# A change to a kernel

A Trainium2 kernel in Tile. Each change is traced through the code before it is run; then its result is given, and at the end why.

## The inputs

From the reference program:

~~~python
D_MODEL = 1024
BATCH = 1
SEQ = 1024
DEPTH = 1
CHUNK = 64
Q_BLOCK = 128
SB_HEADS = 16
SB_HEAD_DIM = D_MODEL // SB_HEADS
SB_WIDTH = SB_HEADS * SB_HEAD_DIM
CONV_WIDTH = D_MODEL
CONV_K = 3
N_BRANCH = 2
FFN_HIDDEN = -(-8 * D_MODEL // (3 * 256)) * 256
IN_WIDTH = 3 * SB_WIDTH + 3 * CONV_WIDTH + N_BRANCH * D_MODEL
EPS = 1e-6
kernel_name = "stickbreak_shortconv_griffin_adaln_block"
_drawn_inputs = setup_inputs
def setup_inputs(seed: int = 0) -> dict:
    key = jax.random.key(seed)
    ks = jax.random.split(key, 18)
    f32 = jnp.float32
    def nrm(k, shape, fan_in):
        return jax.random.normal(k, shape, f32) * (fan_in ** -0.5)
    def gain(k, shape):
        return 1.0 + 0.02 * jax.random.normal(k, shape, f32)
    return {
        "x": jax.random.normal(ks[0], (BATCH, SEQ, D_MODEL), f32),
        "c": jax.random.normal(ks[1], (BATCH, D_MODEL), f32),
        "ada_w": nrm(ks[2], (DEPTH, D_MODEL, 6 * D_MODEL), D_MODEL),
        "ada_b": 0.02 * jax.random.normal(ks[3], (DEPTH, 6 * D_MODEL), f32),
        "ln1_g": gain(ks[4], (DEPTH, D_MODEL)),
        "w_in": nrm(ks[5], (DEPTH, D_MODEL, IN_WIDTH), D_MODEL),
        "q_norm_g": gain(ks[6], (DEPTH, SB_HEAD_DIM)),
        "k_norm_g": gain(ks[7], (DEPTH, SB_HEAD_DIM)),
        "conv_w": nrm(ks[8], (DEPTH, CONV_K, CONV_WIDTH), CONV_K),
        "w_branch_a": nrm(ks[9], (DEPTH, SB_WIDTH, D_MODEL), SB_WIDTH),
        "w_branch_b": nrm(ks[10], (DEPTH, CONV_WIDTH, D_MODEL), CONV_WIDTH),
        "w_out": nrm(ks[11], (DEPTH, D_MODEL, D_MODEL), D_MODEL),
        "ln2_g": gain(ks[12], (DEPTH, D_MODEL)),
        "w_ffn_gate": nrm(ks[13], (DEPTH, D_MODEL, FFN_HIDDEN), D_MODEL),
        "w_ffn_up": nrm(ks[14], (DEPTH, D_MODEL, FFN_HIDDEN), D_MODEL),
        "w_ffn_down": nrm(ks[15], (DEPTH, FFN_HIDDEN, D_MODEL), FFN_HIDDEN),
    }
def setup_inputs(seed=0):
    import zlib
    import numpy as np
    out = dict(_drawn_inputs(seed))
    spreads = {}
    factors = {'ln1_g': 2.738, 'q_norm_g': 8.0, 'k_norm_g': 8.0, 'ln2_g': 5.273}
    for name, (base, spread) in spreads.items():
        noise = np.random.default_rng([zlib.crc32(name.encode()), seed]).standard_normal(out[name].shape)
        drawn = base * np.exp(spread * noise) if base else spread * noise
        out[name] = __import__('jax').numpy.asarray(drawn.astype(out[name].dtype))
    for name, factor in factors.items():
        out[name] = (out[name] * factor).astype(out[name].dtype)
    return out
~~~

## The kernel

This version passes the check below. Parts that the changes do not touch are left out, as marked.

~~~python
from contextlib import ExitStack
import numpy as np
import concourse.bass as bass
import concourse.tile as tile
from concourse import mybir
from concourse.masks import make_identity
F32 = mybir.dt.float32
F32R = mybir.dt.float32r
AF = mybir.ActivationFunctionType
ALU = mybir.AluOpType
AX = mybir.AxisListType
PSUM = bass.MemoryType.PSUM
DRAM = bass.MemoryType.DRAM
P = 128
T = 1024
D = 1024
KT = D // P
H = 16
DH = 64
HID = 2816
SECS = (2, 4, 3, 5)
NH = HID // P
EPS = 1e-6
def block_kernel(tc, x, x_t, cols, ada_1, ada_2, ada_row, w_q, w_kv, w_v1, w_cg, w_a, w_b, w_o, w_g, w_u, w_d, out):
    nc = tc.nc
    st = ExitStack()
    const = st.enter_context(tc.tile_pool(name="const", bufs=1, reuse_waits="tile"))
    bigp = st.enter_context(tc.tile_pool(name="bigp", bufs=1, reuse_waits="tile"))
    drp = st.enter_context(tc.tile_pool(name="drp", bufs=1, space=DRAM))
    uid = [0]
    def nm(s):
        uid[0] += 1
        return f"{s}_{uid[0]}"
    def big():
        return bigp.tile([P, KT, 512], F32R, tag="big", bufs=4, name=nm("big"))
    wps = [None, 0]
    def open_w(name, n):
        es = ExitStack()
        wps[:] = [es.enter_context(tc.tile_pool(name=name, bufs=1, reuse_waits="tile")), n]
        return es
    def load_w(src):
        wp, bufs = wps
        raw = gw.tile([P, 1024], F32, tag="raw", bufs=GR, name=nm("raw"))
        nc.sync.dma_start(raw, src)
        hi = wp.tile([P, 1024], F32R, tag="whi", bufs=bufs, name=nm("whi"))
        lo = wp.tile([P, 1024], F32R, tag="wlo", bufs=bufs, name=nm("wlo"))
        nc.scalar.activation(hi, raw, AF.Copy)
        nc.vector.tensor_tensor(out=lo, in0=raw, in1=hi.bitcast(F32), op=ALU.subtract)
        return hi, lo
    d_q = [drp.tile([KT, P, T], F32, name=f"d_q{e}") for e in range(2)]
    d_k = [drp.tile([KT, P, T], F32, name=f"d_k{e}") for e in range(2)]
    d_v = [drp.tile([T + 1, n], F32, name=f"d_v{n}_{e}") for e, n in enumerate((512, 256, 256))]
    d_yb = [[drp.tile([P, KT, 512], F32, name=f"d_yb{e}{n}") for n in range(2)] for e in range(2)]
    d_ya = [drp.tile([P, KT, 512], F32, name=f"d_ya{n}") for n in range(2)]
    d_sga = drp.tile([KT, P, T], F32, name="d_sga")
    d_sgb = drp.tile([KT, P, T], F32, name="d_sgb")
    d_y = drp.tile([KT, P, T], F32, name="d_y")
    d_mb = drp.tile([KT, P, T], F32, name="d_mb")
    d_x1 = drp.tile([KT, P, T], F32, name="d_x1")
    d_t = {q: drp.tile([P, 2, 4, 512], F32, name=f"d_t{q}") for q in (6, 3, 5, 4)}
# ... lines 61 to 70 stand in the diff
    sel0 = const.tile([P, 30], F32, name="sel0")
    nc.vector.memset(sel0, 0.0)
    nc.vector.memset(sel0[:DH, 14:15], 1.0)
    nc.vector.memset(sel0[DH:, 15:16], 1.0)
    sel = const.tile([P, 30], F32R, name="sel")
    nc.scalar.activation(sel, sel0, AF.Copy)
    nhalf = const.tile([P, 8], F32, name="nhalf")
    nc.vector.memset(nhalf, -0.5)
    cst = const.tile([P, 98], F32, name="cst")
    nc.scalar.dma_start(cst, cols)
    ct, ln1, ln2 = cst[:, 0:8], cst[:, 8:16], cst[:, 16:24]
    acol = cst[:, 24:56].rearrange("p (m k) -> p m k", m=4)
    cw = cst[:, 56:80].rearrange("p (k t) -> p k t", k=8)
    qgc, kgc = cst[:, 80:81], cst[:, 81:82]
    gcol = cst[:, 82:98].rearrange("p (m k) -> p m k", m=2)
    nc.vector.tensor_scalar(out=qgc, in0=qgc, scalar1=0.125, scalar2=None, op0=ALU.mult)
    mod = const.tile([P, 4, 8], F32, name="mod")
    gmod = const.tile([P, 2, 8], F32, name="gmod")
    onec = const.tile([P, 1], F32, name="onec")
    nc.vector.memset(onec, 1.0)
# ... lines 91 to 96 stand in the diff
            r = pool.tile([P, 8], F32, tag="rs_r", bufs=3, name=nm("rs_r"))[:, :w]
# ... lines 98 to 107 stand in the diff
    def tt(eng, out, a, b, op):
        eng.tensor_tensor(out=out, in0=a, in1=b, op=op)
    psA = ExitStack()
    pps = psA.enter_context(tc.tile_pool(name="psA", bufs=1, space=PSUM, reuse_waits="tile"))
    def ps_pj():
        return pps.tile([P, 512], F32, tag="pj", bufs=6, name=nm("pj"))
    def ps_tr():
        return pps.tile([P, 512], F32, tag="tr", bufs=2, name=nm("tr"))
    md = ps_pj()
    GR, NG, GS, GS2 = 2, 2, 4, 3
    gws = ExitStack()
    gw = gws.enter_context(tc.tile_pool(name="wpl", bufs=1, reuse_waits="tile"))
    sw = open_w("wpa", 6)
    def in_order(i0):
        prev = {}
        for i in nc.cur_bb.bb.instructions[i0:]:
            if i.engine in prev:
                tc.add_manual_dep(i, prev[i.engine].name,
                                  mybir.DependencyInfo(mybir.DependencyClass.NoSync, mybir.DependencyReason.DATA),
                                  reason="in_order")
            prev[i.engine] = i
        return [prev[e] for e in prev if e in (nc.vector.engine, nc.scalar.engine)]
    sx = ExitStack()
    xp = sx.enter_context(tc.tile_pool(name="phx", bufs=1, side="right", reuse_waits="tile"))
    sa_ = ExitStack()
    adp = sa_.enter_context(tc.tile_pool(name="adp", bufs=1, side="right", reuse_waits="tile"))
    i0 = len(nc.cur_bb.bb.instructions)
    s1 = ExitStack()
    sp = s1.enter_context(tc.tile_pool(name="start", bufs=1, reuse_waits="tile"))
    xts = xp.tile([P, KT, T], F32, name="xts")
    def xt(k, n=None):
        ns = slice(0, T) if n is None else slice(n * 512, n * 512 + 512)
        return xts[:, k, ns]
    xqs = [bigp.tile([P, 4, D], F32, tag="big", bufs=4, name=nm("xq")) for n in range(2)]
    xq = [xqs[i // 4][:, i % 4, :] for i in range(8)]
    rs = sp.tile([P, T], F32, name="rs")
    cab = sp.tile([P, D], F32, name="cab")
    nc.scalar.dma_start(cab, ada_row[0:1, :].broadcast_to([P, D]))
    for i in range(8):
        nc.sync.dma_start(xq[i], x[i * P:(i + 1) * P, :])
    def load_x(k):
        nc.sync.dma_start(xt(k), x_t[k])
    wq = []
    MC0, MC = 3, 2
    ads = []
    def load_ada(e):
        ad = adp.tile([P, 2, D], F32, tag="ada", bufs=2, name=nm("ada")) if e % 3 < 2 else sp.tile(
            [P, 2, D], F32, tag="ada", bufs=1, name=nm("ada"))
        nc.sync.dma_start(ad, ada_1[e])
        ads.append(ad)
    def load_wq(qt):
        wp, bufs = wps
        raw = gw.tile([P, 1024], F32, tag="raw", bufs=GR, name=nm("raw"))
        nc.sync.dma_start(raw, w_kv[qt // 4, qt % 4])
        hi = wp.tile([P, 1024], F32R, tag="whi", bufs=bufs, name=nm("whi"))
        lo = wp.tile([P, 1024], F32R, tag="wlo", bufs=bufs, name=nm("wlo"))
        wraw.append(raw)
        wq.append((hi, lo))
    wraw = []
    def split_hi(k):
        cs = slice(k % 2 * 512, k % 2 * 512 + 512)
        nc.scalar.activation(wq[k // 2][0][:, cs], wraw[k // 2][:, cs], AF.Copy)
# ... lines 170 to 173 left out
    def split_w(q):
        hi, lo = wq[q]
        nc.scalar.activation(hi, wraw[q], AF.Copy)
# ... lines 177 to 186 left out
    a1 = const.tile([P, 8], F32, name="a1")
    def mod_sum(e):
# ... lines 189 to 192 left out
        nc.vector.tensor_tensor(out=mod[:, 0:2, e], in0=msum, in1=acol[:, 0:2, e], op=ALU.add)
        nc.vector.scalar_tensor_tensor(out=a1[:, e:e + 1], in0=mod[:, 1, e:e + 1], scalar=1.0,
# ... lines 195 to 199 left out
    for i in range(8):
# ... lines 201 to 205 left out
        if i % 4 == 3:
            rts.append(rstd_of(ss1[:, i - 3:i + 1], 1.0 / D, sp, 4, eng=nc.vector))
# ... lines 208 to 215 left out
        src = xt(k, *n)
        nc.vector.scalar_tensor_tensor(out=src, in0=src, scalar=a1[:, k:k + 1],
                                       in1=rsp[n[0]] if n else rs, op0=ALU.mult, op1=ALU.mult)
    def make_hi(k, n):
        src = xt(k, n)
        nc.scalar.activation(hh[n][:, k, :], src, AF.Identity, bias=mod[:, 0, k:k + 1])
    def make_lo(k, n):
        src = xt(k, n)
        nc.vector.scalar_tensor_tensor(out=hl[n][:, k, :], in0=src, scalar=mod[:, 0, k:k + 1],
                                       in1=hh[n][:, k, :].bitcast(F32), op0=ALU.add, op1=ALU.subtract)
    def mm_tok(ps, i, w, k0, k1, parts=(0, 1, 2)):
        n, t0 = i // 4, (i % 4) * P
        for k in range(k0, k1):
# ... lines 229 to 247 left out
    for n in range(2):
        nc.scalar.activation(rs[:, n * 512:(n + 1) * 512], rsp[n], AF.Copy)
# ... lines 250 to 256 left out
    def real(k, i0, i1):
        for parts in ((0,), (1,), (2,)):
            for i in range(i0, i1):
# ... lines 260 to 278 left out
    s1.close()
    sa_.close()
    s2 = ExitStack()
    ap = s2.enter_context(tc.tile_pool(name="pha", bufs=1, reuse_waits="tile"))
    s2b = ExitStack()
    mp = s2b.enter_context(tc.tile_pool(name="phm", bufs=1, side="right", reuse_waits="tile"))
    dsh = const.tile([P, 4], F32, name="dsh")
    def factors():
        tt(nc.vector, dsh, mod[:, 0, 4:8], mod[:, 0, 0:4], ALU.subtract)
        for j in range(4):
# ... lines 289 to 291 left out
            def parts(q, t):
                ts = mp.tile([P, 2, 512], F32R, tag="ts", bufs=3, name=nm("ts"))
                nc.scalar.activation(ts[:, 0], t, AF.Copy)
# ... lines 295 to 300 left out
            fac_of(b[0][0], mod[:, 0, j:j + 1], b[1][1], ALU.add)
            yield
            fac_of(b[1][0], mod[:, 0, 4 + j:5 + j], b[0][0], ALU.subtract)
# ... lines 304 to 311 left out
    def finish_k(ps, i, ch):
        sq = gw.tile([P, 512], F32, tag="wlo", bufs=GS, name=nm("qsq"))
        nc.scalar.activation(sq, ps, AF.Square)
        ss = ap.tile([P, 8], F32, tag="qss", bufs=3, name=nm("qss"))
        nc.vector.tensor_reduce(out=ss, in_=sq.rearrange("p (h d) -> p h d", d=DH), op=ALU.add, axis=AX.X)
# ... lines 317 to 332 left out
    def finish_v(ps, i):
# ... lines 334 to 336 left out
        else:
            nc.scalar.activation(vs, ps, AF.Copy)
# ... lines 339 to 348 left out
    ends = in_order(i0)
    for e in range(3):
        nc.scalar.dma_start(d_v[e][0:1], mk[0:1, :d_v[e].shape[1]])
    def more():
        with tc.issue_after(ends[0]), tc.issue_after(ends[1]):
            next(ml, None)
    for cc in (1, 2):
        w = wq[4:] if cc == 1 else [load_w(w_kv[cc, j]) for j in range(4)]
        for i in range(8):
# ... lines 358 to 361 left out
            tails.append(finish_k(ps, i, cc - 1))
# ... lines 363 to 370 left out
    ftx = ExitStack()
    ftp = ftx.enter_context(tc.tile_pool(name="phft", bufs=1, side="right", reuse_waits="tile"))
# ... lines 373 to 377 left out
    def g_raw(src):
        raw = gw.tile([P, 1024], F32, tag="raw", bufs=GR, name=nm("raw"))
        last_raw[0] = nc.sync.dma_start(raw, src)
        return raw
    last_raw = [None]
    split_at = [gw]
    def g_split(src):
        split_at.append(split_at.pop(0))
        hi, lo = (split_at[0].tile([P, 512], F32R, tag=t_, bufs=GS if split_at[0] is gw else GS2, name=nm(t_))
                  for t_ in ("whi", "wlo"))
        nc.scalar.activation(hi, src, AF.Copy)
# ... lines 389 to 391 left out
    def g_prod(w, q):
        ps = g_bank()
        half_prod(ps, w, *fac[q])
# ... lines 395 to 399 left out
    pre = {}
    def first_two(g):
        sec, j = gates[g]
        raw = g_raw(w_of(sec, j))
        return g_prod(g_split(raw[:, :512]), 0), g_prod(g_split(raw[:, 512:]), 1)
    for g in range(NG):
        pre[g] = first_two(g)
# ... lines 407 to 412 left out
    s2.close()
    sw.close()
    sg_ = ExitStack()
    gp = sg_.enter_context(tc.tile_pool(name="phg1", bufs=1, reuse_waits="tile"))
    split_at.append(gp)
# ... lines 418 to 423 left out
    def mods_later():
        csb, cab = g_big()[:, :D], gp.tile([P, D], F32, tag="tr", bufs=2, name=nm("cab"))
        nad = 0
        nc.scalar.dma_start(cab, ada_row[0:1, :].broadcast_to([P, D]))
# ... lines 428 to 430 left out
        for q, sec in enumerate(SECS):
            ms = gp.tile([P, 8], F32, tag="msum", bufs=2, name=nm("msum"))
            for k in range(KT):
                tag = ("uu", "sq", "uu", "sq", "tr")[nad % 5]
                ad = g_big()[:, :D] if tag == "uu" else gp.tile([P, D], F32, tag=tag, bufs=2, name=nm("ad"))
# ... lines 436 to 440 left out
            if sec in (3, 4):
                tt(nc.vector, mod[:, sec - 1], ms, acol[:, sec - 1], ALU.add)
# ... lines 443 to 453 left out
    def put_q(c, m, n):
        sq2, hl_ = (gp.tile([P, 2, 512], F32R, tag=t_, bufs=2, name=nm("gt")) for t_ in ("sq", "tr"))
# ... lines 456 to 459 left out
        nc.scalar.activation(sh, c, AF.Copy)
# ... lines 461 to 463 left out
        pmm.append((m, n, sh, sl))
    def sum_q(m, n, *sq):
        for t in sq:
            nc.tensor.matmul(ssq[n], sel[:, 14 - 2 * m:30 - 2 * m], t, start=(nss[n] == 0), stop=(nss[n] == 15))
            nss[n] += 1
    def end_q():
        ss = [g_tile()[:H] for n in range(2)]
        for n in range(2):
            nc.scalar.activation(ss[n], ssq[n], AF.Copy)
# ... lines 473 to 484 left out
    def put_u(c, m, n):
# ... lines 486 to 494 left out
        elif not uc.get(m):
            raise ValueError(m)
        y = g_tile()
        nc.scalar.activation(y, u[:, s + 2:s + 514], AF.Copy, scale=cw[:, m, 2:3])
# ... lines 499 to 507 left out
    for g, (sec, j) in enumerate(gates):
        raw, raw2 = raws
        p1, p2 = pre[g] if g in pre else (g_prod(g_split(raw[:, :512]), 0), g_prod(g_split(raw[:, 512:]), 1))
        a11, a12, a21, a22 = raw[:, :512], raw[:, 512:], raw2[:, :512], raw2[:, 512:]
        s1, s2_, s3, s4 = (gp.tile([P, 512], F32, tag=f"ws{q}", bufs=1, name=nm("ws")) for q in range(4))
        tt(nc.gpsimd, s3, a11, a21, ALU.subtract)
        tt(nc.gpsimd, s2_, a22, s3, ALU.subtract)
        tt(nc.gpsimd, s1, a21, a22, ALU.add)
        ws4 = nc.gpsimd.tensor_tensor(out=s4, in0=a12, in1=s2_, op=ALU.subtract)
        if g + 1 < len(gates):
            raws = two_raw(g + 1)
        c11, c21, c12, c22 = (gp.tile([P, 512], F32, tag=f"c{q}", bufs=2, name=nm("c")) for q in range(4))
        def put(c, m, n):
            if sec == 5:
                pend.append((c, m, n))
            elif sec > 2:
                nc.scalar.activation(c, c, AF.Sigmoid)
                nc.scalar.dma_start((d_sga, d_sgb)[sec - 3][m, :, n * 512:(n + 1) * 512], c)
            elif sec == 1:
                ccs[m, n] = c
            elif n == 1 and m >= 4:
                ccs["late"] = c
            else:
                put_u(c, m, n)
                if n == 0 and m >= 4:
                    put_u(ccs["late"], m, 1)
        def later():
# ... lines 535 to 538 left out
            elif g > 3 and not pmm:
                with tc.issue_after(ws4.ins):
                    next(eq, None)
        nc.scalar.activation(c11, p1, AF.Copy)
        p4 = g_prod(g_split(a22), 3) if g + 1 == len(gates) else None
        p6 = g_prod(g_split(s2_), 5)
        tt(nc.vector, c21, p6, c11, ALU.add)
        tt(nc.vector, c11, p2, c11, ALU.add)
        put(c11, j, 0)
        later()
        p5 = g_prod(g_split(s1), 4)
        tt(nc.vector, c12, p5, c21, ALU.add)
        p7 = g_prod(g_split(s3), 6)
# ... lines 552 to 554 left out
        tt(nc.vector, c21, p7, c21, ALU.add)
        p3 = g_prod(g_split(s4), 2)
        tt(nc.vector, c12, p3, c12, ALU.add)
        put(c12, j, 1)
        later()
        p4 = p4 or g_prod(g_split(a22), 3)
        tt(nc.vector, c21, p4, c21, ALU.add)
        later()
        put(c21, j + 4, 0)
# ... lines 564 to 574 left out
    psB = ExitStack()
    pps = psB.enter_context(tc.tile_pool(name="psB", bufs=1, space=PSUM, reuse_waits="tile"))
    fpool = ExitStack()
    fp = fpool.enter_context(tc.tile_pool(name="phf", bufs=1, reuse_waits="tile"))
    fqpool = ExitStack()
    ptp = fqpool.enter_context(tc.tile_pool(name="php", bufs=1, side="right", reuse_waits="tile"))
    fq = fqpool.enter_context(tc.tile_pool(name="phg", bufs=1, side="right", reuse_waits="tile"))
    s3 = ExitStack()
    bp = s3.enter_context(tc.tile_pool(name="phb", bufs=1, reuse_waits="tile"))
    NPT = 5
    pts = [ptp.tile([P, D], F32, name=f"pt{j}") for j in range(NPT)]
    def att_load(h):
        pr, e0 = h // 2, (h % 2) * DH
        sqt = bp.tile([P, T], F32R, tag="sq", bufs=2, name=nm("sqt"))
# ... lines 589 to 602 left out
    def att_dv(h):
# ... lines 604 to 608 left out
        nc.scalar.activation(vt[:, :, :DH], dv, AF.Copy)
# ... lines 610 to 615 left out
    def turn_vlast(e, vl):
# ... lines 617 to 619 left out
        nc.scalar.activation(vlast[:, 8 * e:8 * e + 8].rearrange("p h i -> p (h i)"), tr[:DH, :64], AF.Copy)
# ... lines 621 to 628 left out
    def att_scores(h, i):
        sqt, skh, skl = hd[h]
        n = (i + 1) * P
        off = D - n
# ... lines 633 to 643 left out
        rev = slice(D - 1, off - 1 if off else None, -1)
        nc.vector.tensor_tensor_scan(out=pt[:, rev], data0=pt[:, rev], data1=mk[:, rev], initial=1.0,
                                     op0=ALU.mult, op1=ALU.max)
        yield m / 512 * 0.43
    def att_trans(h, i):
        pt, off = ptof.pop((h, i)), D - (i + 1) * P
        for b0 in range(0, i + 1, 4):
# ... lines 651 to 661 left out
            nc.scalar.activation(th[:, :nb, c0:c0 + P], src, AF.Copy)
# ... lines 663 to 686 left out
    def attention():
        steps = [(h, i) for h in range(H) for i in (LAST if h == H - 1 else ORDER)]
        for s in range(len(steps) + DAV):
            if s < len(steps):
                h, i = steps[s]
                if s % 8 == (0 if h else 3) and h + 1 < H:
                    with tc.issue_after(lastld[0].ins):
# ... lines 694 to 696 left out
                if s == 54:
                    with tc.issue_after(lastld[0].ins):
# ... lines 699 to 710 left out
    def load_ch(src):
        raw = g_raw(src)
        return g_split(raw[:, :512]), g_split(raw[:, 512:])
    def mm_ch(ps, w, ah, al, k0=0, k1=KT):
        for k in range(k0, k1):
# ... lines 716 to 720 left out
    def fillers():
        for e in range(2):
            w = []
            for j in range(2):
                with tc.issue_after(lastld[0].ins) if e else ExitStack():
                    raw = g_raw(w_v1[e, j])
                w += [g_split(raw[:, :512]), g_split(raw[:, 512:])]
            for i in range(8):
# ... lines 729 to 739 left out
                nc.scalar.activation(vs, ps, AF.Copy)
# ... lines 741 to 743 left out
        for m, n in [(m, n) for m in range(KT - 2) for n in range(2)] + [(m, n) for n in range(2) for m in (KT - 2, KT - 1)]:
# ... lines 745 to 757 left out
            nc.scalar.activation(yh, y, AF.Copy)
# ... lines 759 to 763 left out
        for n in range(2):
            yh.append(big())
            yl.append(big())
# ... lines 767 to 786 left out
    fl = fillers()
    ta = tf = 0.0
    ratio = (FILL - TAIL) / ATT
    def fill(to):
        nonlocal tf
        while tf < to:
            d_ = next(fl, None)
            if d_ is None:
                break
            tf += d_
    with tc.high_priority():
# ... lines 798 to 801 left out
        for j in range(HEAD):
            next(fl)
    at_ = attention()
    while True:
        with tc.high_priority():
            ca_ = next(at_, None)
        if ca_ is None:
            break
        ta += ca_
        with tc.issue_after(lastz[0].ins):
            fill(min(ta * ratio, FILL - TAIL))
    fill(FILL - TAIL)
    with tc.issue_after(lastav[0].ins):
        for _ in fl:
# ... lines 816 to 818 left out
    scp = ExitStack()
    cpa = scp.enter_context(tc.tile_pool(name="phca", bufs=1, side="right", reuse_waits="tile"))
    wo = []
    def split_wo(raw, pool, bufs, tags=("whi", "wlo", "whi", "wlo")):
        for c in range(2):
            hi = pool.tile([P, 512], F32R, tag=tags[2 * c], bufs=bufs, name=nm("whi"))
            lo = pool.tile([P, 512], F32R, tag=tags[2 * c + 1], bufs=bufs, name=nm("wlo"))
            src = raw[:, c * 512:(c + 1) * 512]
            nc.scalar.activation(hi, src, AF.Copy)
            tt(nc.vector, lo, src, hi.bitcast(F32), ALU.subtract)
            wo.append((hi, lo))
    slots = [("va", 1), ("vb", 1), ("skl", 2), ("sq", 2), ("skh", 2), ("vt", 2), ("skl", 2), ("sq", 2), ("skh", 2),
             ("ath", 3), ("atl", 3), ("ath", 3), ("atl", 3), ("ath", 3), ("atl", 3), ("vt", 2)]
    yah, yal = ([[None] * KT for n in range(2)] for e in range(2))
    for n in range(2):
        for k in range(KT):
            yr = fp.tile([P, 512], F32, tag="yr", bufs=2, name=nm("yr"))
            nc.sync.dma_start(yr, d_ya[n][:, k, :])
            tag, bufs = slots[n * KT + k]
            ya2 = bp.tile([P, 2, 512], F32R, tag=tag, bufs=bufs, name=nm("ya"))
            h_, l_ = ya2[:, 0], ya2[:, 1]
            nc.scalar.activation(h_, yr, AF.Copy)
            tt(nc.vector, l_, yr, h_.bitcast(F32), ALU.subtract)
            yah[n][k], yal[n][k] = h_, l_
    mh, mlo = [None] * 2, [None] * 2
    for m in range(KT):
        if m == KT - 1:
            split_wo(g_raw(w_o[0]), cpa, 1, ("c00", "c10", "c01", "c11"))
        w = load_ch(w_a[m])
        for n in range(2):
            sa = fp.tile([P, 512], F32, tag="sgi", bufs=2, name=nm("sgi"))
            nc.sync.dma_start(sa, d_sga[m, :, n * 512:(n + 1) * 512])
            mb = fp.tile([P, 512], F32, tag="st", bufs=3, name=nm("mb"))
            nc.sync.dma_start(mb, d_mb[m, :, n * 512:(n + 1) * 512])
            ps = ps_f()
            mm_ch(ps, w, yah[n], yal[n])
            nc.vector.tensor_tensor(out=sa, in0=ps, in1=sa, op=ALU.mult)
            nc.vector.tensor_tensor(out=sa, in0=sa, in1=mb, op=ALU.add)
            if m == 0:
                mh[n] = big()
                mlo[n] = big()
            nc.scalar.activation(mh[n][:, m, :], sa, AF.Copy)
            nc.vector.tensor_tensor(out=mlo[n][:, m, :], in0=sa, in1=mh[n][:, m, :].bitcast(F32), op=ALU.subtract)
    s3.close()
    fpool.close()
    gws.close()
    psB.close()
    psD = ExitStack()
    pps = psD.enter_context(tc.tile_pool(name="psD", bufs=1, space=PSUM, reuse_waits="tile"))
    sw = ExitStack()
    wp = sw.enter_context(tc.tile_pool(name="wpd", bufs=1, reuse_waits="tile"))
    s6 = ExitStack()
    dp = s6.enter_context(tc.tile_pool(name="phd", bufs=1, reuse_waits="tile"))
    s5 = ExitStack()
    hp = s5.enter_context(tc.tile_pool(name="phh", bufs=1, side="right", reuse_waits="tile"))
# ... lines 874 to 880 stand in the diff
        hi = wp.tile([P, 512], F32R, tag="whi", bufs=9, name=nm("whi"))
        lo = wp.tile([P, 512], F32R, tag="wlo", bufs=9, name=nm("wlo"))
        nc.scalar.activation(hi, src, AF.Copy)
        nc.vector.tensor_tensor(out=lo, in0=src, in1=hi.bitcast(F32), op=ALU.subtract)
        return hi, lo
    pend_split = []
    def split_next():
        hi, lo, src = pend_split.pop(0)
        nc.scalar.activation(hi, src, AF.Copy)
        tt(nc.vector, lo, src, hi.bitcast(F32), ALU.subtract)
    def plan_split(src, pool=None, bufs=9):
        pool = pool or wp
        hi = pool.tile([P, 512], F32R, tag="whi", bufs=bufs, name=nm("whi"))
        lo = pool.tile([P, 512], F32R, tag="wlo", bufs=bufs, name=nm("wlo"))
        pend_split.append((hi, lo, src))
        return hi, lo
    a2 = const.tile([P, 8], F32, name="a2")
    nc.vector.scalar_tensor_tensor(out=a2, in0=mod[:, 3, :], scalar=1.0, in1=ln2, op0=ALU.add, op1=ALU.mult)
    dsh2 = const.tile([P, 4], F32, name="dsh2")
    tt(nc.vector, dsh2, mod[:, 2, 4:8], mod[:, 2, 0:4], ALU.subtract)
    xb = [[hp.tile([P, 4, 512], F32, name=f"xb{e}{n}") for n in range(2)] for e in range(2)]
    acc = [None, None]
    def load_xi(m, n):
        xi = dp.tile([P, 512], F32, tag="xr", bufs=2, name=nm("xr"))
        nc.sync.dma_start(xi, x_t[m, :, n * 512:n * 512 + 512])
        return xi
    def wo_prod(m, n):
        ps = bank()
        mm_ch(ps, wo[2 * m:2 * m + 2], mh[n], mlo[n])
        return ps
    def wo_end(m, n, ps, xi):
        x1 = xb[m // 4][n][:, m % 4, :]
        nc.vector.scalar_tensor_tensor(out=x1, in0=ps, scalar=gmod[:, 0, m:m + 1], in1=xi, op0=ALU.mult, op1=ALU.add)
        if m == 0:
            acc[n] = dp.tile([P, 512], F32, tag="acc", bufs=2, name=nm("acc"))
            sq = acc[n]
        else:
            sq = dp.tile([P, 512], F32, tag="sq", bufs=2, name=nm("sq"))
        nc.scalar.activation(sq, x1, AF.Square)
        nc.scalar.dma_start(d_x1[m, :, n * 512:n * 512 + 512], x1)
        if 0 < m < KT - n:
            tt(nc.gpsimd, acc[n], acc[n], sq, ALU.add)
        return sq
    def sum2(n, parts):
        ss = bank()
        for i in range(4):
            for q, s in enumerate(parts):
                nc.tensor.matmul(ss[:, i:i + 1], s[:, i * P:(i + 1) * P], onec, start=(q == 0), stop=(q == len(parts) - 1))
        return rstd_of(ss[:, :4], 1.0 / D, dp, 4, eng=nc.vector)
    def spread2(r):
        rb = bank()
        for i in range(4):
            nc.tensor.matmul(rb[:, i * P:(i + 1) * P], r[:, i:i + 1].broadcast_to([P, P]), ident, start=True, stop=True)
        return rb
    def norm2(m, n, rb):
        x1 = xb[m // 4][n][:, m % 4, :]
        nc.vector.scalar_tensor_tensor(out=x1, in0=x1, scalar=a2[:, m:m + 1], in1=rb, op0=ALU.mult, op1=ALU.mult)
        return x1
    def split_b(hi, lo, m, x1):
        nc.scalar.activation(hi, x1, AF.Identity, bias=mod[:, 2, m:m + 1])
        nc.vector.scalar_tensor_tensor(out=lo, in0=x1, scalar=mod[:, 2, m:m + 1], in1=hi.bitcast(F32), op0=ALU.add,
                                       op1=ALU.subtract)
    NJ = NH // 2
    def prod(ps, w, q):
        half_prod(ps, w, rh[q], rl[q])
    i0 = len(nc.cur_bb.bb.instructions)
    stt = nc.vector.scalar_tensor_tensor
    xs = lambda e, n, j: xb[e][n][:, j]
    def wo_weights(m):
        raw = load_raw(w_o[m])
        for c in range(2):
            k = 2 * m - 2 + c
            wo.append(plan_split(raw[:, c * 512:(c + 1) * 512], *(() if k < 9 else (dp, 5))))
    xis = {(0, 0): load_xi(0, 0)}
    wo_weights(1)
    wo_weights(2)
    split_next()
    split_next()
    for m in range(KT):
        nxt = (m + 1, 0) if m + 1 < KT else (0, 1)
        xis[nxt] = load_xi(*nxt)
        if m + 3 < KT:
            wo_weights(m + 3)
        for _ in range(2 if m + 2 < KT else 0):
            split_next()
        ps = wo_prod(m, 0)
        wo_end(m, 0, ps, xis.pop((m, 0)))
    bh, bl = big(), big()
    rh = [bh[:, 0:4], bh[:, 4:8], None, None, None, None, None]
    rl = [bl[:, 0:4], bl[:, 4:8], None, None, None, None, None]
    PRE = [(0, 0), (0, 1), (1, 0), (1, 1)]
    pw = []
    def pre_weights(g):
# ... lines 974 to 991 stand in the diff
                nc.scalar.activation(xs(1, 0, k - 4), xs(1, 0, k - 4), AF.Identity, bias=mod[:, 2, k:k + 1])
# ... lines 993 to 1011 stand in the diff
    def ctile(tag, pool=None):
        return (pool or cp).tile([P, 512], F32, tag=tag, bufs=1, name=nm(tag))
    pre = {}
    def pre_prod(g, half):
        ps = bank()
# ... lines 1017 to 1030 stand in the diff
    th, tl = big(), big()
    rh[4], rh[5], rl[4], rl[5] = th[:, 4:8], th[:, 0:4], tl[:, 4:8], tl[:, 0:4]
# ... lines 1033 to 1107 stand in the diff
    wq4 = plan_split(a22)
# ... lines 1109 to 1115 stand in the diff
    def ct(tag, bufs):
        return cp.tile([P, 512], F32, tag=tag, bufs=bufs, name=nm(tag))
    def strassen(j, e, src):
        c12, c22 = ct(f"c2{e}", 1), ct(f"c3{e}", 1)
        if (j, e) == (0, 0):
            c11, c21 = ca[0]
            tt(nc.vector, c12, p5, c21, ALU.add)
            tt(nc.vector, c22, p7, c12, ALU.add)
            tt(nc.vector, c21, p7, c21, ALU.add)
# ... lines 1125 to 1135 stand in the diff
                p1, p2 = bank(), bank()
                prod(p1, split(a11), 0)
                prod(p2, split(a12), 1)
# ... lines 1139 to 1153 stand in the diff
        tt(nc.vector, c12, q5, c21, ALU.add)
        q7 = bank()
        prod(q7, split(s3), 6)
        tt(nc.vector, c22, q7, c12, ALU.add)
        tt(nc.vector, c21, q7, c21, ALU.add)
        q3 = bank()
        prod(q3, split(s4), 2)
        tt(nc.vector, c12, q3, c12, ALU.add)
        q4 = bank()
        prod(q4, split(a22), 3)
        tt(nc.vector, c21, q4, c21, ALU.add)
        return c11, c12, c21, c22
    d_f = {(q, j): drp.tile([P, 1024], F32, name=f"d_f{q}_{j}") for q in range(7) for j in range(NJ)}
    def put_f(q, j, src):
        fs = cp.tile([P, 2, 512], F32R, tag="fs", bufs=3, name=nm("fs"))
        nc.scalar.activation(fs[:, 0], src, AF.Copy)
# ... lines 1170 to 1179 stand in the diff
        feng = nc.vector if j == NJ - 1 else nc.gpsimd
        put_f(0, j, f11)
        put_f(1, j, f21)
        fa, fb = ct("fa", 1), ct("fb", 1)
        tt(feng, fa, f12, f22, ALU.add)
        tt(feng, fb, fa, f11, ALU.subtract)
        put_f(5, j, fb)
        put_f(4, j, fa)
        tt(feng, fb, f21, fb, ALU.subtract)
        tt(feng, fa, f11, f12, ALU.subtract)
        put_f(6, j, fa)
        put_f(2, j, fb)
        put_f(3, j, f22)
    s7.close()
    scp.close()
    s6.close()
    s8 = ExitStack()
    e2 = s8.enter_context(tc.tile_pool(name="phe2", bufs=1, reuse_waits="tile"))
    wd = [bigp.tile([P, 4, 1024], F32, tag="big", bufs=4, name=nm("wd")) for n in range(4)]
    wd = [w_[:, n, :] for w_ in wd for n in range(4)] + [e2.tile([P, 1024], F32, name=nm("wdx")) for n in range(2 * NJ - 16)]
    def get_f(q, j):
        f = e2.tile([P, 2, 512], F32R, tag="f", bufs=6, name=nm("f"))
        last_f[0] = nc.sync.dma_start(f.rearrange("p a t -> p (a t)").bitcast(F32), d_f[q, j])
        return f
    last_f = [None]
    ftiles = {}
    def load_wd(ht, ch):
        cs = slice(ch * 512, ch * 512 + 512)
        nc.sync.dma_start(wd[ht][:, cs], w_d[ht * P:(ht + 1) * P, cs])
    for ht in range(NJ):
        load_wd(ht, 0)
        if ht < 7:
            ftiles[0, ht] = get_f(0, ht)
    u2t = [e2.tile([P, 512], F32, name=f"u2t{t}") for t in range(4)]
    vt = [e2.tile([P, 512], F32, name=f"vt{t}") for t in range(4)]
    def down(ps, q, rhs, last=False):
        def mm(t, j, f, w):
            c = slice(0, 512) if len(ps) == 4 or t < 3 else slice(t // 4 * 256, t // 4 * 256 + 256)
            o = ps[t][:, :c.stop - c.start]
            wh, wl = (v[:, t % 4 * P:(t % 4 + 1) * P] for v in w)
            nc.tensor.matmul(o, wh, f[:, 0, c], start=(j == 0), stop=False)
            nc.tensor.matmul(o, wh, f[:, 1, c], start=False, stop=False)
            nc.tensor.matmul(o, wl, f[:, 0, c], start=False, stop=(j == NJ - 1))
        ts = range(4) if len(ps) == 4 else (0, 1, 2, 3, 7)
        held = []
        for j in range(NJ):
            f = ftiles.pop((q, j)) if (q, j) in ftiles else get_f(q, j)
            if q in (1, 2, 5):
                with tc.issue_after(last_f[0].ins):
                    load_wd(j if q == 5 else NJ + j, 0 if q == 1 else 1)
            w = split(rhs(j))
            if last and j >= NJ - 4:
                held.append((j, f, w))
# ... lines 1233 to 1238 left out
    def finish(src, add, n, t, ch):
# ... lines 1240 to 1242 left out
        with tc.issue_after(last_f[0].ins):
# ... lines 1244 to 1248 left out
    R0, R1 = wd[:NJ], wd[NJ:]
    c0, c1 = slice(0, 512), slice(512, 1024)
    pa = [bank() for t in range(4)]
    down(pa, 0, lambda j: R0[j][:, c0])
    for t in range(4):
        nc.scalar.activation(u2t[t], pa[t], AF.Copy)
    pb = [bank() for t in range(4)]
# ... lines 1256 to 1272 left out
    p3 = [e2.tile([P, 512], F32, name=f"p3{t}") for t in range(4)]
    pa = [bank() for t in range(4)]
    down(pa, 2, lambda j: R1[j][:, c1])
    for t in range(4):
        nc.scalar.activation(p3[t], pa[t], AF.Copy)
    pb = [bank() for t in range(4)]
# ... lines 1279 to 1281 left out
    pa = [bank() for t in range(4)]
    down(pa, 4, r_t1)
    for t in range(4):
        tt(nc.vector, vt[t], pa[t], u2t[t], ALU.add)
        finish(p3[t], vt[t], 0, t, 1)
    pb = [bank() for t in range(4)]
# ... lines 1288 to 1291 left out
    pa = [bank() for t in range(4)]
    pa = {t: b for t, b in zip((0, 1, 2, 3, 7), pa + [bank()])}
    for t in range(4):
        xo = e2.tile([P, 512], F32, tag="xo", bufs=2, name=nm("xo"))
        with tc.issue_after(last_f[0].ins):
# ... lines 1297 to 1300 left out
        for e, c, ps in ((nc.sync, slice(0, 256), pa[3]), (nc.scalar, slice(256, 512), pa[7])) if t == 3 else (
                (nc.sync, slice(0, 512), pa[t]),):
# ... lines 1303 to 1309 left out
def kernel(x, c, ada_w, ada_b, ln1_g, w_in, q_norm_g, k_norm_g, conv_w,
# ... lines 1311 to 1321 left out
    ab = np.asarray(ada_b)[0].reshape(6, D)
# ... lines 1323 to 1329 left out
    arrays = {
# ... lines 1331 to 1333 left out
        "ada_1": cc(aw[:, :, :2].transpose(3, 4, 2, 0, 1).reshape(KT, P, 2, D)),
        "ada_2": cc(aw[:, :, SECS].transpose(2, 3, 4, 0, 1).reshape(4, KT, P, D)),
        "ada_row": cc(np.asarray(c)),
        "w_q": tcols(wi[:, :D]),
        "w_kv": rows(np.concatenate([wi[:, 2 * D:2 * D + 512], wi[:, D:2 * D]], axis=1)),
        "w_v1": cc(wi[:, 2 * D + 512:3 * D].reshape(2, 4, P, 2, 256).transpose(3, 0, 2, 1, 4).reshape(2, 2, P, 1024)),
        "w_cg": tcols(wi[:, 3 * D:]).reshape(5, KT, P, 1024),
# ... lines 1341 to 1343 left out
        "w_g": tcols(np.asarray(w_ffn_gate)[0]),
        "w_u": tcols(np.asarray(w_ffn_up)[0]),
# ... lines 1346 to 1351 left out
    aps["out"] = nc.dram_tensor("out", (D, T), F32, kind="ExternalOutput").ap()
# ... lines 1353 to 1355 left out
    return r.results[0]["out"].T.reshape(1, T, D)
~~~

## The check

Each version is built for the chip and then run in the instruction-level simulator with its race detector on. The run must end, and the outputs must be finite and agree with the reference within bounds. A version can fail by a data race, a semaphore race, a deadlock, NaN or inf, wrong values, a read of memory that it has not written, or a refusal by the build. The simulator fills memory that was never written with NaN and refuses most reads of bytes that still belong to an earlier tile. Tile gives a tile its slot at its first write; tiles of one tag take their slots in the order in which the code first writes them, while other ready work may be reordered; a deadlock over slots is found when the kernel is built.

## Change 1, to the kernel above

~~~diff
--- before.py
+++ after.py
@@ -61,10 +61,6 @@
     d_h = [drp.tile([P, 4, 512], F32, name=f"d_h{e}") for e in range(2)]
     ident = const.tile([P, P], F32, name="dm")
     make_identity(nc, ident)
-    mk = const.tile([P, D], F32, name="mk")
-    nc.gpsimd.memset(mk, 0.0)
-    nc.gpsimd.affine_select(out=mk[:, D - P:], in_=mk[:, D - P:], compare_op=ALU.is_ge, fill=1.0, base=-1,
-                            pattern=[[-1, P]], channel_multiplier=1)
     one = const.tile([P, 1], F32, name="one")
     nc.vector.memset(one, 1.0)
     nc.scalar.activation(one, one, AF.Sigmoid)
@@ -91,6 +87,10 @@
     rqs = ExitStack()
     rqp = rqs.enter_context(tc.tile_pool(name="rqp", bufs=1, side="right", reuse_waits="tile"))
     rq = rqp.tile([P, 2, 8, H], F32, name="rq")
+    mk = rqp.tile([P, D], F32, name="mk")
+    nc.gpsimd.memset(mk, 0.0)
+    nc.gpsimd.affine_select(out=mk[:, D - P:], in_=mk[:, D - P:], compare_op=ALU.is_ge, fill=1.0, base=-1,
+                            pattern=[[-1, P]], channel_multiplier=1)
     def rstd_of(ss, scale, pool, w, r=None, eng=nc.gpsimd):
         m = pool.tile([P, 8], F32, tag="rs_m", bufs=3, name=nm("rs_m"))
         if r is None:
@@ -98,10 +98,10 @@
         eng.tensor_scalar(out=m[:, :w], in0=ss, scalar1=scale, scalar2=EPS, op0=ALU.mult, op1=ALU.add)
         nc.gpsimd.tensor_tensor(out=r, in0=m[:, :w], in1=nhalf[:, :w], op=ALU.pow)
         return r
-    def half_prod(ps, w, fh, fl):
+    def half_prod(ps, w, fh, fl, k0=0, k1=4):
         wh = w[0].rearrange("p (k m) -> p k m", k=4)
         wl = w[1].rearrange("p (k m) -> p k m", k=4)
-        for k in range(4):
+        for k in range(k0, k1):
             nc.tensor.matmul(ps, wh[:, k, :], fh[:, k, :], start=(k == 0), stop=False)
             nc.tensor.matmul(ps, wh[:, k, :], fl[:, k, :], start=False, stop=False)
             nc.tensor.matmul(ps, wl[:, k, :], fh[:, k, :], start=False, stop=(k == 3))
@@ -874,7 +874,7 @@
     def bank():
         return pps.tile([P, 512], F32, tag="e", bufs=8, name=nm("e"))
     def load_raw(src):
-        raw = wp.tile([P, 1024], F32, tag="raw", bufs=3, name=nm("raw"))
+        raw = wp.tile([P, 1024], F32, tag="raw", bufs=4, name=nm("raw"))
         nc.sync.dma_start(raw, src)
         return raw
     def split(src):
@@ -974,18 +974,25 @@
         j, e = PRE[g]
         raw = load_raw((w_g, w_u)[e][j])
         pw.append((plan_split(raw[:, :512]), plan_split(raw[:, 512:])))
+    spre = []
+    def sums_in_place(ra, rc, s2=None):
+        a11, a12, a21, a22 = ra[:, :512], ra[:, 512:], rc[:, :512], rc[:, 512:]
+        tt(nc.gpsimd, a11, a11, a21, ALU.subtract)
+        if s2 is not None:
+            tt(nc.gpsimd, s2, a22, a11, ALU.subtract)
+            tt(nc.gpsimd, a12, a12, s2, ALU.subtract)
+        tt(nc.gpsimd, a21, a21, a22, ALU.add)
+        return a21, s2, a11, a12, a22
     todo = {2: (0,), 3: (1, 2), 4: (3,), 5: (4, 5), 6: (6,), 7: (7,)}
+    rsum = []
     for m in range(KT):
         if m + 1 < KT:
             xis[m + 1, 1] = load_xi(m + 1, 1)
-        if m < 3:
+        if m < 4:
             pre_weights(m)
-        elif m == 3:
-            pre_weights(3)
-        elif m == 4:
-            ra = load_raw(w_g[0])
-        elif m == 5:
-            rc = load_raw(w_g[NJ])
+        elif m < 6:
+            src = (w_g, w_u)[m - 4]
+            rsum.append((load_raw(src[0]), load_raw(src[NJ])))
         for k in todo.get(m, ()):
             split_b(bh[:, k], bl[:, k], k, norm2(k, 0, rb))
             if k >= 4:
@@ -993,19 +1000,15 @@
         if 2 <= m < 6:
             split_next()
             split_next()
-        if m == 6:
-            a11, a12, a21, a22 = ra[:, :512], ra[:, 512:], rc[:, :512], rc[:, 512:]
-            s1, s2, s3, s4 = a21, wp.tile([P, 512], F32, name="s2"), a11, a12
-            tt(nc.gpsimd, s3, a11, a21, ALU.subtract)
-            tt(nc.gpsimd, s2, a22, s3, ALU.subtract)
+        if m >= 6:
+            spre.append(sums_in_place(*rsum[m - 6], *((wp.tile([P, 512], F32, name="s2"),) if m == 6 else ())))
         ps = wo_prod(m, 1)
         if m == 0:
             r = sum2(0, (acc[0],))
         elif m == 1:
             rb = spread2(r)
         sq = wo_end(m, 1, ps, xis.pop((m, 1)))
-    tt(nc.gpsimd, s4, a12, s2, ALU.subtract)
-    tt(nc.gpsimd, s1, a21, a22, ALU.add)
+    tt(nc.vector, acc[1], acc[1], sq, ALU.add)
     def split_f(q, j, x1, eng=None):
         nc.scalar.activation(rh[q][:, j], x1, AF.Copy)
         tt(eng or nc.vector, rl[q][:, j], x1, rh[q][:, j].bitcast(F32), ALU.subtract)
@@ -1017,14 +1020,17 @@
         prod(ps, pw[g][half], half)
         return ps
     ca = [(ctile(f"c0{e}", cpa), ctile(f"c1{e}", cpa)) for e in range(2)]
-    wq4 = plan_split(s4)
+    s1, s2, s3, s4, a22 = spre[0]
+    wq3 = plan_split(s4)
+    p1 = pre_prod(0, 0)
+    r = sum2(1, (acc[1],))
     split_next()
-    p1 = pre_prod(0, 0)
-    r = sum2(1, (acc[1], sq))
-    p2 = pre_prod(0, 1)
     nc.scalar.activation(ca[0][1], p1, AF.Copy)
-    tt(nc.vector, ca[0][0], p2, ca[0][1], ALU.add)
+    p2 = bank()
+    half_prod(p2, pw[0][1], rh[1], rl[1], 0, 2)
     rb1 = spread2(r)
+    half_prod(p2, pw[0][1], rh[1], rl[1], 2, 4)
+    p1 = pre_prod(1, 0)
     s6.close()
     s6 = ExitStack()
     ep = s6.enter_context(tc.tile_pool(name="phe", bufs=1, reuse_waits="tile"))
@@ -1033,75 +1039,74 @@
     for q in (6, 2, 3):
         rh[q] = ep.tile([P, 4, 512], F32R, name=f"rh{q}")
         rl[q] = ep.tile([P, 4, 512], F32R, name=f"rl{q}")
-    p1 = pre_prod(1, 0)
     def n_b22(j):
         norm2(4 + j, 1, rb1)
         nc.scalar.activation(rh[2][:, j], xs(1, 1, j), AF.Identity, bias=mod[:, 2, 4 + j:5 + j])
     def n_b12(j):
         norm2(j, 1, rb1)
+        tt(nc.gpsimd, xs(0, 0, j), xs(0, 1, j), xs(0, 0, j), ALU.subtract)
     def l_b22(j):
         stt(out=rl[2][:, j], in0=xs(1, 1, j), scalar=mod[:, 2, 4 + j:5 + j], in1=rh[2][:, j].bitcast(F32), op0=ALU.add,
             op1=ALU.subtract)
     def f_t3(j):
-        stt(out=xs(1, 1, j), in0=xs(1, 1, j), scalar=dsh2[:, j:j + 1], in1=xs(0, 1, j), op0=ALU.add, op1=ALU.subtract)
-        tt(nc.gpsimd, xs(0, 1, j), xs(0, 1, j), xs(0, 0, j), ALU.subtract)
+        stt(out=xs(0, 1, j), in0=xs(1, 1, j), scalar=dsh2[:, j:j + 1], in1=xs(0, 1, j), op0=ALU.add, op1=ALU.subtract)
+        nc.scalar.activation(rh[6][:, j], xs(0, 1, j), AF.Copy)
     def f_t2(j):
-        stt(out=xs(0, 0, j), in0=xs(0, 0, j), scalar=mod[:, 2, j:j + 1], in1=xs(1, 1, j), op0=ALU.add, op1=ALU.add)
-        nc.scalar.activation(rh[5][:, j], xs(0, 0, j), AF.Copy)
+        stt(out=xs(1, 1, j), in0=xs(1, 1, j), scalar=mod[:, 2, 4 + j:5 + j], in1=xs(0, 0, j), op0=ALU.add,
+            op1=ALU.subtract)
+        nc.scalar.activation(rh[5][:, j], xs(1, 1, j), AF.Copy)
     def f_lo(q, j, src, eng=nc.vector):
         tt(eng, rl[q][:, j], src, rh[q][:, j].bitcast(F32), ALU.subtract)
+    n_b12(0)
     n_b22(0)
-    n_b12(0)
+    tt(nc.vector, ca[0][0], p2, ca[0][1], ALU.add)
+    nc.scalar.activation(ca[1][1], p1, AF.Copy)
+    n_b12(1)
     n_b22(1)
     l_b22(0)
     f_t3(0)
+    f_t2(0)
+    p2 = pre_prod(1, 1)
+    pre[1, 0] = pre_prod(2, 0), pre_prod(2, 1)
+    pre[1, 1] = pre_prod(3, 0), pre_prod(3, 1)
+    n_b12(2)
+    n_b22(2)
+    tt(nc.vector, ca[1][0], p2, ca[1][1], ALU.add)
+    l_b22(1)
+    f_t3(1)
+    f_t2(1)
+    f_lo(5, 0, xs(1, 1, 0))
+    n_b12(3)
+    n_b22(3)
+    l_b22(2)
+    f_t3(2)
+    f_t2(2)
+    f_lo(5, 1, xs(1, 1, 1))
     wq6 = plan_split(s2)
     split_next()
-    p2 = pre_prod(1, 1)
-    nc.scalar.activation(ca[1][1], p1, AF.Copy)
-    tt(nc.vector, ca[1][0], p2, ca[1][1], ALU.add)
-    pre[0, 1] = ca[1]
-    n_b12(1)
-    f_t2(0)
-    l_b22(1)
-    f_t3(1)
-    n_b22(2)
-    f_lo(5, 0, xs(0, 0, 0))
-    pre[1, 0] = pre_prod(2, 0), pre_prod(2, 1)
-    n_b12(2)
-    f_t2(1)
-    l_b22(2)
-    f_t3(2)
-    n_b22(3)
-    f_lo(5, 1, xs(0, 0, 1))
-    n_b12(3)
-    pre[1, 1] = pre_prod(3, 0), pre_prod(3, 1)
-    f_t2(2)
     l_b22(3)
     f_t3(3)
-    f_lo(5, 2, xs(0, 0, 2))
     f_t2(3)
+    f_lo(5, 2, xs(1, 1, 2))
+    f_lo(5, 3, xs(1, 1, 3))
     p3 = bank()
-    prod(p3, wq4, 2)
-    for j in range(4):
-        nc.scalar.activation(rh[4][:, j], xs(0, 1, j), AF.Copy)
-        if j == 0:
-            f_lo(5, 3, xs(0, 0, 3))
-        f_lo(4, j, xs(0, 1, j))
-        tt(nc.gpsimd, xs(1, 0, j), xs(1, 0, j), xs(0, 0, j), ALU.subtract)
+    prod(p3, wq3, 2)
     c11, c21 = ca[0]
     p6 = bank()
     prod(p6, wq6, 5)
     wq5 = plan_split(s1)
     split_next()
     for j in range(4):
-        split_f(6, j, xs(1, 1, j))
-    tt(nc.vector, c21, p6, c21, ALU.add)
+        nc.scalar.activation(rh[4][:, j], xs(0, 0, j), AF.Copy)
+        f_lo(4, j, xs(0, 0, j))
+        f_lo(6, j, xs(0, 1, j), nc.gpsimd)
     p5 = bank()
     prod(p5, wq5, 4)
     wq7 = plan_split(s3)
     split_next()
+    tt(nc.vector, c21, p6, c21, ALU.add)
     for j in range(4):
+        tt(nc.gpsimd, xs(1, 0, j), xs(1, 0, j), xs(1, 1, j), ALU.subtract)
         split_f(3, j, xs(1, 0, j))
     p7 = bank()
     prod(p7, wq7, 6)
@@ -1109,7 +1114,14 @@
     split_next()
     p4 = bank()
     prod(p4, wq4, 3)
-    in_order(i0)
+    s1, s2, s3, s4, a22 = spre[1]
+    s2 = xs(0, 0, 0)
+    tt(nc.gpsimd, s2, a22, s3, ALU.subtract)
+    tt(nc.gpsimd, s4, s4, s2, ALU.subtract)
+    uq6 = plan_split(s2)
+    split_next()
+    ends = in_order(i0)
+    pre[0, 1] = ca[1]
     s5.close()
     s7 = ExitStack()
     cp = s7.enter_context(tc.tile_pool(name="phc2", bufs=1, side="right", reuse_waits="tile"))
@@ -1125,11 +1137,13 @@
             tt(nc.vector, c12, p3, c12, ALU.add)
             tt(nc.vector, c21, p4, c21, ALU.add)
             return c11, c12, c21, c22
-        raw = load_raw(src[j])
-        a11, a12 = raw[:, :512], raw[:, 512:]
         if (j, e) == (0, 1):
             c11, c21 = pre[j, e]
+            s1, s2, s3, s4, a22 = spre[1]
+            w6 = uq6
         else:
+            raw = load_raw(src[j])
+            a11, a12 = raw[:, :512], raw[:, 512:]
             if (j, e) in pre:
                 p1, p2 = pre[j, e]
             else:
@@ -1139,15 +1153,16 @@
             c11, c21 = (ctile(f"c{q}{e}", cpa) for q in range(2))
             nc.scalar.activation(c21, p1, AF.Copy)
             tt(nc.vector, c11, p2, c21, ALU.add)
-        raw2 = load_raw(src[j + NJ])
-        a21, a22 = raw2[:, :512], raw2[:, 512:]
-        s1, s2, s3, s4 = (ct(f"ws{q}", 1) for q in range(4))
-        tt(nc.gpsimd, s3, a11, a21, ALU.subtract)
-        tt(nc.gpsimd, s2, a22, s3, ALU.subtract)
-        tt(nc.gpsimd, s1, a21, a22, ALU.add)
-        tt(nc.gpsimd, s4, a12, s2, ALU.subtract)
+            raw2 = load_raw(src[j + NJ])
+            a21, a22 = raw2[:, :512], raw2[:, 512:]
+            s1, s2, s3, s4 = (ct(f"ws{q}", 1) for q in range(4))
+            tt(nc.gpsimd, s3, a11, a21, ALU.subtract)
+            tt(nc.gpsimd, s2, a22, s3, ALU.subtract)
+            tt(nc.gpsimd, s1, a21, a22, ALU.add)
+            tt(nc.gpsimd, s4, a12, s2, ALU.subtract)
+            w6 = split(s2)
         q6 = bank()
-        prod(q6, split(s2), 5)
+        prod(q6, w6, 5)
         tt(nc.vector, c21, q6, c21, ALU.add)
         q5 = bank()
         prod(q5, split(s1), 4)
@@ -1170,10 +1185,13 @@
         tt(nc.vector, fs[:, 1], src, fs[:, 0].bitcast(F32), ALU.subtract)
         (nc.gpsimd if j == NJ - 1 else nc.scalar).dma_start(d_f[q, j], fs.rearrange("p a t -> p (a t)").bitcast(F32))
     for j in range(NJ):
-        gate = strassen(j, 0, w_g)
-        for o in gate:
-            nc.scalar.activation(o, o, AF.Silu)
-        up = strassen(j, 1, w_u)
+        with ExitStack() as late:
+            for i in ends if j == 0 else ():
+                late.enter_context(tc.issue_after(i))
+            gate = strassen(j, 0, w_g)
+            for o in gate:
+                nc.scalar.activation(o, o, AF.Silu)
+            up = strassen(j, 1, w_u)
         f11, f12, f21, f22 = gate
         for o, u in zip(gate, up):
             tt(nc.vector, o, u, o, ALU.mult)
~~~

### Trace

**Step 1, the hunks in order.**
- `mk` moves from pool `const` to right-side pool `rqp`.
- `half_prod` gains `k0, k1`.
- `raw` in `wp` goes from 3 to 4 buffers.
- The second `wo` loop loads four raws into `rsum`. `sums_in_place` overwrites them, at m = 6 and 7.
- The last square goes into `acc[1]` on the Vector engine, and `sum2(1, ...)` takes one part.
- `p2` is accumulated in two pieces around `spread2`.
- The factors T1, T2 and T3 land in other `xb` blocks.
- `spre[1]` and `uq6` feed `strassen(0, 1)`, with `s2` in `xs(0, 0, 0)`.
- `ends` orders the Vector and Scalar instructions of the two `strassen` calls and the Silus in the j = 0 trip of the last loop.

**Step 2, `mk`.** Is it written under that name before a read? The memset and `affine_select` stand in the setup, ahead of `mk[0:1, :d_v[e].shape[1]]` and the scan's `mk[:, rev]`. The widest row read is 512 columns, all in the zero part (0 to 895). Its lifetime now ends where `rqs` closes, and that line is left out. The printed lines show no read of `mk` after the scan, and no close of `rqs` before it. This stays a residual risk.

**Step 3, space at the tail.** Per partition, while `phe` is open:
- `wp`: whi and wlo 2·9·2048 = 36864, raw 4·4096 = 16384, s2 2048; sum 55296.
- `phe`: six tiles of 8192; sum 49152.
- `bigp` 65536, `hp` 32768, `cpa` 8192.

These give 210944. The limit is about 208 KiB, leaving about 1,900 for `const`. The printed `const` tiles are ident 512, sel0 and sel 120 each, cst 392, mod 128, and some small ones, below about 1.7 KiB with padding. It is tight. The raw growth is 4096 and `const` loses exactly 4096, so the sum equals that of the version before, provided `rqp` is closed by then. Keeping `rqp` open would already have added rq's 1024 bytes to the earlier version. The close is unprinted.

**Step 4, raw slots.** Four buffers. m = 0 to 3 load R0 to R3. Splits run at m = 2, 3, 4, 5, one raw each. m = 4 loads R4 and R5 into the slots of R0 (split at m = 2) and R1 (m = 3). m = 5 loads R6 and R7. R6 needs R2, split at m = 4. R7 needs R3, whose split is written after the load in the same trip.

Can the load hold up that split? The split sits on the Scalar and Vector engines. It needs whi slots freed by `wo_prod(4, 1)`, and xi tiles loaded earlier: `load_xi(6, 1)` precedes the raw load. Nothing before the split waits for R7, so the sync queue just waits. `sums_in_place` at m = 6 and 7 follows all loads. No cycle.

**Step 5, whi and wlo slots.** `wo` takes k = 0..8 in `wp`, the rest in `dp`. The pre splits at m = 2 need k = 0, 1, last read by `wo_prod(1, 1)`; at m = 5 they need k = 6, 7, last read by `wo_prod(4, 1)`. `wq3` takes k = 8, released by `wo_prod(5, 1)`. `wq6` and later ones come after all `pre_prod` calls in code, so the `pw` tiles free up on TensorE. The `pend_split` queue balances: 14 splits against 2 + 6·2, then 8 against 4·2, then one per plan.

**Step 6, the weight sums.** s3 = a11−a21, s2 = a22−s3, s4 = a12−s2, s1 = a21+a22, in place. Is a21 overwritten before its use in s3? No: `a21 += a22` is last. With `s2` None, a12 is returned untouched, and `tt(nc.gpsimd, s4, s4, s2, ALU.subtract)` finishes it later. The return tuple matches `s1, s2, s3, s4, a22`. Neither a22 is written.

**Step 7, the factors.** With b for a block without its shift:
- `n_b12`: xs(0,0) = b12−b11 = T1; the shifts cancel.
- `f_t3`: xs(0,1) = b22 + dsh2 − b12 = B22−B12 = T3.
- `f_t2`: xs(1,1) = b22 + shift − T1 = T2.
- xs(1,0) = B21−T2, the negated T4, and p4 is added; same sign as before.

Does any read come too late? `l_b22(j)` precedes `f_t2(j)`, each j. T1 is written before `f_t3` overwrites xs(0,1). rh[4] and rl[4] read xs(0,0), rh[6] and rl[6] read xs(0,1), rh[5] and rl[5] read xs(1,1). Cross-engine order comes from the tracked tile accesses. For j = 3 the sequence is the same.

**Step 8, operands.** The new GpSimd operations touch only SBUF; the PSUM page forbids GpSimd any PSUM operand. `norm2`, which reads `rb1` in PSUM, stays on the Vector engine with one PSUM tensor. `f_lo(6, ..., nc.gpsimd)` writes an F32R tile, the one newly visible form; the Trainium skill does not say it is refused. In-place `stt` has out equal to an input at the same elements.

**Step 9, p2 in two pieces.** k = 0 starts, k = 3 stops, and `spread2` runs between. Does its `start=True` clear p2's bits? The PSUM page limits the clear to the one bank written, and `rb1` is another 2 KiB tile. p2's bits survive.

**Step 10, banks.** Eight. At `pre[1, 1]`, rb1, p2 of g = 1 and four pre banks are live, with p2 of g = 0 possible; its add precedes in code. By `p4`, the four pre banks, p3, p5 and p7 hold seven, and p6 is freed by `tt(nc.vector, c21, p6, c21, ALU.add)`, ahead of p7. p4 gets the eighth. `strassen(0, 0)` then drains p5, p7, p3 and p4 without a new bank.

**Step 11, names.** Is p1 or p2 rebound early? ca[0][1] is copied before p1 is rebound; ca[0][0] is added before `p2 = pre_prod(1, 1)`. `pre[0, 1]` is set before `strassen`. In the (0, 1) branch `w6 = uq6`; elsewhere `w6 = split(s2)`. s1, s3, s4 and a22 are bound in both.

**Step 12, `s2 = xs(0, 0, 0)`.** The block's last readers are rh[4] and rl[4] at j = 0, written earlier. The split of `uq6` reads it before `s5.close()`, so the `cp` tiles that take its bytes wait for that read.

**Step 13, the last square and `ends`.** For n = 1 GpSimd adds m = 1..6, and the new Vector add supplies m = 7: eight terms, once each. `issue_after` orders the Vector and Scalar instructions of the two `strassen` calls and the Silus in the j = 0 trip behind the `uq6` split, which depends on nothing in that trip.

**Step 14, weighing.** No fault follows from the printed lines. The riskiest new access is T2 written over xs(1,1), closed by `l_b22(j)` and `f_t3(j)` standing before `f_t2(j)`. What remains is the unprinted close of `rqs` and the tight space. A pass is expected.

Verdict before the run: it passes the check (chance of passing: 86 in 100).

### Result

The version passed the check.

## Why change 1 passed

A near version read memory that it had not written, or went out of bounds:

~~~text
RuntimeError: Attempt to read data for sbuf tensor rl2_11571 (id: 1617) accessed memory that's potentially conflicting with
  - wlo_2217_11011 (line 894, 
~~~

From that version to this one:

~~~diff
--- before.py
+++ after.py
@@ -1070,6 +1070,4 @@
     pre[1, 0] = pre_prod(2, 0), pre_prod(2, 1)
     pre[1, 1] = pre_prod(3, 0), pre_prod(3, 1)
-    p3 = bank()
-    prod(p3, wq3, 2)
     n_b12(2)
     n_b22(2)
@@ -1092,4 +1090,6 @@
     f_lo(5, 2, xs(1, 1, 2))
     f_lo(5, 3, xs(1, 1, 3))
+    p3 = bank()
+    prod(p3, wq3, 2)
     c11, c21 = ca[0]
     p6 = bank()
~~~

The weakest place is the third product, `prod(p3, wq3, 2)`. Through `half_prod` it reads all four slices of `rh[2]` and `rl[2]`. These are new tiles of pool `phe`, filled slice by slice in `n_b22(j)` and `l_b22(j)`. Tile can only make a read wait for writers already traced, so the code order decides. Here the product follows `l_b22(3)`, so all eight slices are written.

The near version put it right after `pre[1, 1]`. There `n_b22(0)`, `n_b22(1)` and only `l_b22(0)` had been written. The matmuls for k = 0 find their data. For k = 1, `rh[2][:, 1]` exists, and the next matmul reads `fl[:, 1, :]`, which is `rl[2][:, 1]`, before `l_b22(1)`. The message names exactly an `rl2` tensor, and bytes that belonged to a `wlo` tile. That tile is likely one of the `dp` ones of `plan_split`, since `s6.close()` comes just before `phe` opens. The refusal rule is the checker's, as the message shows; the order comes from the code.

On a chip. No chip run of this version is shown, and a pass in the simulator leaves that open.

The trace in hindsight. The forecast was right, but no step decided it on the real risk. Step 7 lists the blocks from which `rh[4]`, `rl[4]`, `rh[6]`, `rl[6]`, `rh[5]` and `rl[5]` are made, and does not check that `rh[2]` and `rl[2]` are filled before `prod(p3, wq3, 2)`. Step 14's riskiest access, T2 over `xs(1, 1)`, is sound but is not where the near version broke.

The space sum of 210944 against about 208 KiB, the 14 splits, the eight banks and the eight squares all recount.

Steps 2 and 3 rested on the unprinted close of `rqs`. Step 8 left the GpSimd write to an F32R tile open. The pass settles these for the build and the simulator only.

To carry over. When a product over a tile filled slice by slice is moved among its fillers, list for each k the line that writes each slice, high and low part separately, and check that it stands before the product.
